# A change to a kernel

A Trainium2 kernel in raw Bass. Each change is traced through the code before it is run; then its result is given, and at the end why.

## The inputs

From the reference program:

~~~python
D_MODEL = 1024
BATCH = 1
SEQ = 256
DEPTH = 2
N_META = 16
BLOCK = 128
WINDOW = 128
HEAD_DIM = 64
N_Q_HEADS = D_MODEL // HEAD_DIM
N_KV_HEADS = 4
Q_PER_KV = N_Q_HEADS // N_KV_HEADS
QKV_DIM = (N_Q_HEADS + 2 * N_KV_HEADS) * HEAD_DIM
RWKV_HEAD = 64
RWKV_HEADS = D_MODEL // RWKV_HEAD
DECAY_LORA = max(32, int(round(1.8 * D_MODEL ** 0.5 / 32)) * 32)
AAA_LORA = max(32, int(round(1.8 * D_MODEL ** 0.5 / 32)) * 32)
GATE_LORA = max(32, int(round(0.6 * D_MODEL ** 0.8 / 32)) * 32)
N_MIX = 6
D_FF = 7 * D_MODEL // 2
N_EXPERTS = 8
TOP_K = 2
N_ATTN = (DEPTH + 1) // 2
N_RWKV = DEPTH // 2
NORM_EPS = 1e-5
GN_EPS = 64e-5
kernel_name = 'hybrid_swa_sink_rwkv7_moe_meta'
_drawn_inputs = setup_inputs
def setup_inputs(seed: int = 0) -> dict:
    key = jax.random.key(seed)
    ks = iter(jax.random.split(key, 48))
    nrm = lambda shape, scale: jax.random.normal(next(ks), shape, jnp.float32) * scale
    gain = lambda shape: 1.0 + nrm(shape, 0.02)
    D, F, E = D_MODEL, D_FF, N_EXPERTS
    NA, NR = N_ATTN, N_RWKV
    ND, NM = N_ATTN, N_RWKV
    return {
        'x': nrm((BATCH, SEQ, D), 1.0),
        'meta_tokens': nrm((N_META, D), 1.0),
        'mixer_norm': gain((DEPTH, D)),
        'ffn_norm': gain((DEPTH, D)),
        'attn_w_qkv': nrm((NA, D, QKV_DIM), D ** -0.5),
        'attn_q_norm': gain((NA, HEAD_DIM)),
        'attn_k_norm': gain((NA, HEAD_DIM)),
        'attn_sinks': nrm((NA, N_Q_HEADS), 0.5),
        'attn_w_o': nrm((NA, N_Q_HEADS * HEAD_DIM, D), (N_Q_HEADS * HEAD_DIM) ** -0.5),
        'rwkv_mix': jax.random.uniform(next(ks), (NR, N_MIX, D), jnp.float32),
        'rwkv_w0': jax.random.uniform(next(ks), (NR, D), jnp.float32, -2.0, 2.0),
        'rwkv_w1': nrm((NR, D, DECAY_LORA), D ** -0.5),
        'rwkv_w2': nrm((NR, DECAY_LORA, D), DECAY_LORA ** -0.5),
        'rwkv_a0': nrm((NR, D), 0.1),
        'rwkv_a1': nrm((NR, D, AAA_LORA), D ** -0.5),
        'rwkv_a2': nrm((NR, AAA_LORA, D), AAA_LORA ** -0.5),
        'rwkv_g1': nrm((NR, D, GATE_LORA), D ** -0.5),
        'rwkv_g2': nrm((NR, GATE_LORA, D), GATE_LORA ** -0.5),
        'rwkv_k_k': 0.85 + nrm((NR, D), 0.02),
        'rwkv_k_a': gain((NR, D)),
        'rwkv_r_k': nrm((NR, RWKV_HEADS, RWKV_HEAD), 0.1),
        'rwkv_w_r': nrm((NR, D, D), D ** -0.5),
        'rwkv_w_k': nrm((NR, D, D), D ** -0.5),
        'rwkv_w_v': nrm((NR, D, D), D ** -0.5),
        'rwkv_w_o': nrm((NR, D, D), D ** -0.5),
        'rwkv_gn_w': gain((NR, D)),
        'rwkv_gn_b': nrm((NR, D), 0.02),
        'ffn_w_gate': nrm((ND, D, F), D ** -0.5),
        'ffn_w_up': nrm((ND, D, F), D ** -0.5),
        'ffn_w_down': nrm((ND, F, D), F ** -0.5),
        'moe_router': nrm((NM, D, E), D ** -0.5),
        'moe_w_gate': nrm((NM, E, D, F), D ** -0.5),
        'moe_w_up': nrm((NM, E, D, F), D ** -0.5),
        'moe_w_down': nrm((NM, E, F, D), F ** -0.5),
    }
def setup_inputs(seed=0):
    import zlib
    import numpy as np
    out = dict(_drawn_inputs(seed))
    spreads = {}
    factors = {'attn_q_norm': 3.126,
     'attn_k_norm': 3.024,
     'attn_sinks': 25.624,
     'rwkv_k_k': 40.047,
     'rwkv_k_a': 2.688,
     'rwkv_gn_w': 2.906}
    for name, (base, spread) in spreads.items():
        noise = np.random.default_rng([zlib.crc32(name.encode()), seed]).standard_normal(out[name].shape)
        drawn = base * np.exp(spread * noise) if base else spread * noise
        out[name] = __import__('jax').numpy.asarray(drawn.astype(out[name].dtype))
    for name, factor in factors.items():
        out[name] = (out[name] * factor).astype(out[name].dtype)
    return out
~~~

## The kernel

This version passes the check below. Parts that the changes do not touch are left out, as marked.

~~~python
import math
from contextlib import ExitStack
import concourse.bass as bass
from concourse import mybir
F32 = mybir.dt.float32
F32R = mybir.dt.float32r
I32 = mybir.dt.int32
ALU = mybir.AluOpType
ACT = mybir.ActivationFunctionType
AX = mybir.AxisListType.X
P = 128
D = 1024
KC = D // P
META = 16
SEQ = 256
T = META + SEQ
HEADS, KVH, HD = 16, 4, 64
PAIRS = HEADS // 2
FF = 3584
BLK = 512
FB = FF // BLK
QB = BLK // P
EXPERTS = 8
EPS, GN_EPS = 1e-5, 64e-5
CH = 64
PAD = CH - META
NCH = (PAD + T) // CH
TP = NCH * CH
# ... lines 29 to 32 left out
class Own:
    def __init__(self, eng):
        self.eng, self.count, self.last = eng, {}, None
    def done(self, ins, sem):
        ins.then_inc(sem, 1)
        k = id(sem)
        self.count[k] = self.count.get(k, 0) + 1
        self.last = (sem, k)
        return ins
    def settle(self):
        sem, k = self.last
        self.eng.wait_ge(sem, self.count[k])
def build(nc, x, meta_tokens, mixer_norm, ffn_norm, attn_w_qkv, attn_q_norm, attn_k_norm, attn_sinks, attn_w_o,
# ... lines 46 to 49 left out
    with ctx:
        def sb(name, shape, dt=F32):
            return ctx.enter_context(nc.sbuf_tensor(name, shape, dt))
        def sem(name):
            return ctx.enter_context(nc.semaphore(name))
# ... lines 55 to 63 stand in the diff
        expno = sb("expno", [P, 2, EXPERTS])
        expno8 = sb("expno8", [P, 2, EXPERTS])
# ... lines 66 to 76 left out
        chunkdecay = sb("chunkdecay", [P, PAIRS, NCH])
        NEXT = EXPERTS + 1
        route = sb("route", [P, 16, 2, NEXT])
        rcol = sb("rcol", [P, 8, 2])
        ranks = sb("ranks", [P, 3, NEXT])
        npass_i = sb("npass_i", [P, 1], I32)
        normcol = sb("normcol", [P, 3, 2])
        ARENA = 50016
# ... lines 85 to 87 left out
        NRAW, NRING = 7, 4
        with nc.sbuf_tensor("under_raw", [P, RAW], F32), nc.sbuf_tensor("raw_w", [P, NRAW, HALF], F32) as raw_w, \
# ... lines 90 to 95 left out
        def area(off, *dims):
            n = 1
            for d in dims:
                n *= d
            assert off + n <= ARENA, (off, dims)
            v = arena[:, off:off + n]
            if len(dims) == 2:
                v = v.rearrange("p (a b) -> p a b", a=dims[0])
            elif len(dims) == 3:
                v = v.rearrange("p (a b c) -> p a b c", a=dims[0], b=dims[1])
            elif len(dims) == 4:
                v = v.rearrange("p (a b c d) -> p a b c d", a=dims[0], b=dims[1], c=dims[2])
            return v
        hT = area(0, KC, T)
        SLOT0 = KC * T
        SLOT = KC * BLK
        NSLOT = 6
# ... lines 113 to 115 left out
        UT = SLOT0 + NSLOT * SLOT
        uT = area(UT, KC, T + 1)
        A0 = UT + KC * (T + 1)
# ... lines 119 to 137 left out
        ARR = ARENA - (6 * PAIRS * TP + 2 * PAIRS * SEQ)
        r_a, kk_a, k_a, b_a, v_a, w_a = [area(ARR + n * PAIRS * TP, PAIRS, TP) for n in range(6)]
        g_a = area(ARR + 6 * PAIRS * TP, PAIRS, SEQ)
        bonus = area(ARR + 6 * PAIRS * TP + PAIRS * SEQ, PAIRS, SEQ)
        X4 = SLOT0 + 4 * SLOT
# ... lines 143 to 145 left out
        assert X4 + 6528 + 4 * T <= UT
        cum = area(A0, 2, TP)
# ... lines 148 to 162 stand in the diff
        assert UT + 2048 <= ARR
        utok = area(0, 2, D)
# ... lines 165 to 173 left out
        ps = ctx.enter_context(nc.psum_tensor("ps", [P, 8, 512], F32))
        QK = [0, 1, 2, 3, 8, 9, 10, 11, 4, 5, 6, 7]
        ld_x = [sem("ld_x0"), sem("ld_x1")]
# ... lines 177 to 184 stand in the diff
        qk_mm, qk_sq, qk_ss, qk_std, qk_n, v_mm, v_cp = [sem(n) for n in (
            "qk_mm", "qk_sq", "qk_ss", "qk_std", "qk_n", "v_mm", "v_cp")]
        sc_mm, sc_rd, sc_max, sc_exp, p_ok, pt_mm, pt_a, pt_d, pv_mm, o_cp = [sem(n) for n in (
            "sc_mm", "sc_rd", "sc_max", "sc_exp", "p_ok", "pt_mm", "pt_a", "pt_d", "pv_mm", "o_cp")]
        wo_mm, wo_add = sem("wo_mm"), sem("wo_add")
        gate_mm, up_mm, ffn_silu, ffn_mul, down_mm, down_q, down_add = [sem(n) for n in (
            "gate_mm", "up_mm", "ffn_silu", "ffn_mul", "down_mm", "down_q", "down_add")]
        xx_ok, mixk_ok = sem("xx_ok"), sem("mixk_ok")
        mix_ok, mix_used, lora_h, l2_mm, l2_ev, pr_mm, pr_ev = [sem(n) for n in (
            "mix_ok", "mix_used", "lora_h", "l2_mm", "l2_ev", "pr_mm", "pr_ev")]
# ... lines 195 to 204 stand in the diff
            "n4_ss", "n4_std", "utok_ok", "utT_mm", "utT_cp", "lg_mm", "lg_sub", "lg_exp", "mask_ok", "rank_mm", "npass_ok")]
        sel_ok, xg_mm, xg_hi, xg_ev, st_mm, st_ev = [sem(n) for n in ("sel_ok", "xg_mm", "xg_hi", "xg_ev", "st_mm", "st_ev")]
        raw_in = [sem(f"raw_in{n}") for n in range(NRAW)]
        w_hi, w_lo, w_used, et_hi = sem("w_hi"), sem("w_lo"), sem("w_used"), sem("et_hi")
        et_mm, e_silu, e_h, et_ev, ye_ev, es_mm, es_add = [sem(n) for n in (
            "et_mm", "e_silu", "e_h", "et_ev", "ye_ev", "es_mm", "es_add")]
        acc_done, out_sem = sem("acc_done"), sem("out_sem")
# ... lines 212 to 218 left out
        TURNS = EXPERTS // 2
        LATE = {0: (1, 0, 0), 1: (1, 2, 2), FB + 1: (0, 0, 4), FB + 2: (0, 2, 6)}
        AHEAD = 2
# ... lines 222 to 230 stand in the diff
                return w.rearrange("(k p) n -> p k n", p=P)[:, :, n * BLK:(n + 1) * BLK]
            def load(s, dst, src):
                sp.dma_start(dst, src).then_inc(slot_in[s], 16)
            wqkv, wo = attn_w_qkv[0], attn_w_o[0]
            wg, wu, wd = ffn_w_gate[0], ffn_w_up[0], ffn_w_down[0]
            for t in range(2):
                sp.dma_start(xtok[:, t, :], x[0, t * P:(t + 1) * P, :]).then_inc(ld_x[t], 16)
            sp.wait_ge(ld_par, 160)
# ... lines 239 to 273 left out
            for s, w, n, s_, used in ((0, rwkv_w_r, 0, pr_mm, 4), (1, rwkv_w_r, 1, pr_mm, 8), (2, rwkv_w_v, 0, mix_used, 3),
                                      (3, rwkv_w_v, 1, l2_mm, 24), (0, rwkv_w_o, 0, pr_mm, 12), (1, rwkv_w_o, 1, pr_mm, 16)):
                sp.wait_ge(s_, used)
# ... lines 277 to 280 left out
            def expert_tiles(i, it, a, b):
                for m in range(a, b):
                    (kind, q), h = TILES[m // 2], m % 2
                    e, f = 2 * i + q // FB, q % FB
                    sp.wait_ge(w_lo, it * NHALF + (m + 1))
                    if kind < 2:
                        dst = raw_w[:, m % NRAW, :].rearrange("p (k n) -> p k n", k=KC // 2)
                        src = (we_g, we_u)[kind][e, :, h * (KC // 2):(h + 1) * (KC // 2), f * BLK:(f + 1) * BLK]
                    else:
# ... lines 290 to 296 stand in the diff
            expert_tiles(0, TURNS, 0, AHEAD)
            sp.wait_ge(npass_ok, 1)
# ... lines 299 to 304 left out
            sp.wait_ge(acc_done, 1)
            sp.dma_start(out[0].rearrange("(t p) d -> p t d", p=P), acc).then_inc(out_sem, 16)
            sp.wait_ge(out_sem, 16)
        @block.gpsimd
        def _(pool):
            g = nc.gpsimd
            own = Own(pool)
            def one(ins, s_=pool_own):
                own.done(ins, s_)
                own.settle()
            def keep(v, pattern, base, mult, op=ALU.is_ge, fill=0.0):
                one(g.affine_select(out=v, in_=v, pattern=pattern, compare_op=op, fill=fill, base=base,
                                    channel_multiplier=mult))
            def fill(v, value):
                one(g.memset(v, value))
# ... lines 320 to 329 left out
            keep(attmask[:, SEG[2][0]:NSC], [[-1, META]], 0, 1, fill=NEG)
            fill(headones[:, :], 1.0)
# ... lines 332 to 353 stand in the diff
            keep(before[:, :], [[1, P]], -1, -1)
# ... lines 355 to 360 left out
            one(g.memset(kz[:, :, :, :], 0.0), kz_zero)
# ... lines 362 to 367 stand in the diff
            fill(th_w[HD:P, :], 0.0)
            fill(th_a[0:HD, :], 0.0)
            for lo in (32, 64, 96):
                fill(sg_b[lo:lo + 32, :], 0.0)
# ... lines 372 to 398 stand in the diff
            pe.wait_ge(ident_ok, 1)
# ... lines 400 to 473 left out
            for c in range(PAIRS):
# ... lines 475 to 479 left out
                for h in range(2):
                    p1, p2, p0 = [scores[:, b, h, o:o + n] for o, n in SEG]
                    hs = slice(h * P, (h + 1) * P)
# ... lines 483 to 594 left out
            for j in range(3 * KC):
# ... lines 596 to 607 left out
                last.then_inc(l2_mm, 1)
            pe.wait_ge(lora_h, 4)
            for j in range(KC, 3 * KC):
                project(j)
                if 12 <= j < 20:
# ... lines 613 to 706 stand in the diff
                        k = 4 * half + q
                        last = tr(ps[:, 2 * t + half, q * P:(q + 1) * P], hT[:, k, META + t * P:META + (t + 1) * P], ident[:, :])
                    last.then_inc(ht_mm, 1)
            for m in range(PAIRS):
                if m >= 4:
                    pe.wait_ge(gn_x, m - 3)
                mm(ps[:, 4 + m % 4, 0:SEQ], headones[:, :], w_a[:, m, CH:TP], start=True, stop=True).then_inc(gn_mm, 1)
# ... lines 714 to 776 left out
            with pe.Fori(0, n) as pas:
                first = pas * TURNS
# ... lines 779 to 854 left out
        def _(act):
# ... lines 856 to 927 left out
            def out_copy(c):
                act.wait_ge(pv_mm, c + 1)
                for h in range(2):
                    rows = slice(h * HD, (h + 1) * HD)
# ... lines 932 to 986 left out
            def decays(m):
                act.wait_ge(cum_ok, m + 1)
                if m >= 1:
                    act.wait_ge(dec_done, m)
# ... lines 991 to 994 left out
            for j in range(KC, 3 * KC):
                take(j)
                if 10 <= j < 18:
                    decays(j - 10)
# ... lines 999 to 1038 stand in the diff
                own.done(A(acc[:, t, half * 512:(half + 1) * 512], ps[:, b, :], ACT.Copy), ht_cp)
            for m in range(PAIRS):
# ... lines 1041 to 1074 left out
            with act.Fori(0, n) as pas:
                tokens(0, pas * (TURNS * 4 + 2))
                with act.Fori(0, TURNS) as i:
                    it = pas * TURNS + i
                    tables = it * 2 + pas
                    def made(n_):
# ... lines 1081 to 1102 left out
        def _(dve):
# ... lines 1104 to 1136 left out
            def head_norm(i):
# ... lines 1138 to 1144 left out
                else:
                    for h in range(2):
                        rows = slice(h * HD, (h + 1) * HD)
# ... lines 1148 to 1268 left out
            dve.wait_ge(pads_zero, 3)
            for m in range(PAIRS):
                dve.wait_ge(pr_ev, KC + 1 + m)
# ... lines 1272 to 1278 left out
                v.tensor_tensor(r_a[:, m, :], r_a[:, m, :], expo[:, 0, :], ALU.mult)
                v.tensor_copy(chunkdecay[:, m, :], expo[:, 0, :].rearrange("p (c i) -> p c i", c=NCH)[:, :, CH - 1])
# ... lines 1281 to 1363 stand in the diff
                o = w_a[:, m, CH:TP]
                own.done(v.scalar_tensor_tensor(o, ps[:, 4 + m % 4, 0:SEQ], -1.0 / HD, o, ALU.mult, ALU.add), gn_x)
# ... lines 1366 to 1396 left out
            wide = lambda n: rcol[:, n, :].unsqueeze(2).to_broadcast([P, 2, EXPERTS])
# ... lines 1398 to 1457 left out
            with dve.Fori(0, n) as pas:
# ... lines 1459 to 1496 left out
                            tokens(1, tables * 2 + 2)
# ... lines 1498 to 1505 stand in the diff
        'attn_w_o', 'rwkv_mix', 'rwkv_w0', 'rwkv_w1', 'rwkv_w2', 'rwkv_a0', 'rwkv_a1', 'rwkv_a2', 'rwkv_g1', 'rwkv_g2',
        'rwkv_k_k', 'rwkv_k_a', 'rwkv_r_k', 'rwkv_w_r', 'rwkv_w_k', 'rwkv_w_v', 'rwkv_w_o', 'rwkv_gn_w', 'rwkv_gn_b',
        'ffn_w_gate', 'ffn_w_up', 'ffn_w_down', 'moe_router', 'moe_w_gate', 'moe_w_up', 'moe_w_down']
def kernel(**inputs):
# ... lines 1510 to 1515 left out
    for name in _INS:
        a = _np.ascontiguousarray(inputs[name])
        arrays[f"in_{name}"] = a
        args.append(nc.dram_tensor(f"in_{name}", a.shape, _mybir.dt.from_np(a.dtype), kind="ExternalInput").ap())
    args.append(nc.dram_tensor("out_0", (1, SEQ, D), _mybir.dt.float32, kind="ExternalOutput").ap())
# ... lines 1521 to 1523 left out
~~~

## The check

Each version is built for the chip and then run in the instruction-level simulator with its race detector on. The run must end, and the outputs must be finite and agree with the reference within bounds. A version can fail by a data race, a semaphore race, a deadlock, NaN or inf, wrong values, a read of memory that it has not written, or a refusal by the build. The simulator fills memory that was never written with NaN and refuses most reads of bytes that still belong to an earlier tile. The race detector takes semaphore waits and drains, with what follows from them, as order. Queue order serves between TensorE's matmuls and transposes, except in the row-tile case below; on another engine it does not order a compute instruction's write after an earlier compute instruction's read, whatever the distance. It also counts as data races, when nothing orders them, two engines on one PSUM bank and 32-partition quadrant, reads included; two matmuls from different row tiles of one tiling mode into one bank and quadrant; and two Pool instructions in which different Q7 cores both read or both write the same 16 partitions, the cores being counted from each operand's start partition. A wait on an engine's compute instruction covers its earlier compute instructions. Most reads of SBUF or PSUM bytes last written under another tensor's name are refused, padding included.

## Change 1, to the kernel above

~~~diff
--- before.py
+++ after.py
@@ -55,9 +55,8 @@
         ident = sb("ident", [P, P])
         ones = sb("ones", [P, P])
         headones = sb("headones", [P, P])
-        levelmask = sb("levelmask", [P, 5, P])
-        level1T = sb("level1T", [P, P])
-        causal = sb("causal", [P, 2, P])
+        wide = sb("wide", [P, P])
+        mask64 = sb("mask64", [P, 9, CH])
         reset = sb("reset", [P, TP])
         slotno = sb("slotno", [P, P])
         before = sb("before", [P, P])
@@ -148,15 +147,21 @@
         expo = area(A0 + 2 * TP, 3, TP)
         assert A0 + 5 * TP <= ARR
         wk = SLOT0 + 2 * SLOT
-        ARt = area(X4 + 2176, PAIRS, 2, P)
-        Bt = area(UT - 1024, PAIRS, P)
-        Kt, Vt = area(UT, PAIRS, P), area(UT + 1024, PAIRS, P)
-        S = area(A0, PAIRS, P)
-        Bs, Ks, Vs, X, XT, Y = [area(wk + n * 1024, PAIRS, P) for n in range(6)]
-        NA = area(wk + 6144, PAIRS, 2, P)
-        KA = area(wk + 8192, PAIRS, 2, P)
-        RHS, U = [area(X4 + 4224 + n * 1024, PAIRS, P) for n in range(2)]
-        assert wk + 10240 <= X4 + 2176 and X4 + 4224 + 2048 <= UT - 1024 and X4 + 6528 <= UT - 1024
+        RA = area(ARR, 2, PAIRS, TP)
+        FIRST = PAIRS * CH
+        both = [None] + [(area(wk + FIRST + (2 * c - 2) * FIRST, 2, PAIRS, CH),
+                          area(X4 + 2560 + FIRST + (2 * c - 2) * FIRST, 2, PAIRS, CH)) for c in range(1, NCH)]
+        BAa = [area(wk, PAIRS, CH)] + [both[c][0][:, 1] for c in range(1, NCH)]
+        KAa = [area(X4 + 2560, PAIRS, CH)] + [both[c][1][:, 1] for c in range(1, NCH)]
+        Y = area(X4, NCH, PAIRS, CH)
+        Dg = area(X4, NCH - 1, PAIRS, CH)
+        X = area(X4 + 7168, PAIRS * NCH, CH)
+        XS = wk + 4608
+        XT = area(XS, PAIRS * NCH, CH)
+        RHS, U = [area(XS + 2560 + n * FIRST, PAIRS, CH) for n in range(2)]
+        S = [area(UT + 2176 + n * FIRST, PAIRS, CH) for n in range(2)]
+        Sd = area(UT + 2176 + 2 * FIRST, PAIRS, CH)
+        assert XS + 2560 + 2 * FIRST <= X4 and X4 + 7168 + 2560 <= UT + 2176 and UT + 2176 + 3 * FIRST <= ARR
         gn_std = area(UT, PAIRS, SEQ)
         gn_sq = area(ARR + 4096, PAIRS, SEQ)
         gainrow = area(ARR + 6144, D)
@@ -177,8 +182,8 @@
         ld_meta, ld_par, ld_small, ld_gain, ld_router = [sem(n) for n in (
             "ld_meta", "ld_par", "ld_small", "ld_gain", "ld_router")]
         slot_in = [sem(f"slot_in{s}") for s in range(NSLOT)]
-        pool_own, ident_ok, consts_ok, kw_ok, kz_zero, pads_zero, work_zero = [sem(n) for n in (
-            "pool_own", "ident_ok", "consts_ok", "kw_ok", "kz_zero", "pads_zero", "work_zero")]
+        pool_own, ident_ok, consts_ok, kw_ok, kz_zero, pads_zero, masks_ok = [sem(n) for n in (
+            "pool_own", "ident_ok", "consts_ok", "kw_ok", "kz_zero", "pads_zero", "masks_ok")]
         act_own, dve_own = sem("act_own"), sem("dve_own")
         in_tr, in_x, in_rest = sem("in_tr"), sem("in_x"), sem("in_rest")
         norm_sq, norm_ss, norm_std, norm_u = [sem(n) for n in ("norm_sq", "norm_ss", "norm_std", "norm_u")]
@@ -195,10 +200,10 @@
         kk_ok, kk_sq, kk_ss, kk_ev, kk_nrm, kk_done, rk_ok, rk_mm, rk_ev = [sem(n) for n in (
             "kk_ok", "kk_sq", "kk_ss", "kk_ev", "kk_nrm", "kk_done", "rk_ok", "rk_mm", "rk_ev")]
         cum_ok, dec_exp, dec_done = [sem(n) for n in ("cum_ok", "dec_exp", "dec_done")]
-        bd_ar, bd_b, bd_kv, ap_mm, ap_ev, tr_mm, tr_ev = [sem(n) for n in (
-            "bd_ar", "bd_b", "bd_kv", "ap_mm", "ap_ev", "tr_mm", "tr_ev")]
-        y_mm, y_ev, x_mm, x_ok, rhs_mm, rhs_ev, u_mm, u_ev, ot_mm, ot_ev, s_mm, s_ok, rec_own = [sem(n) for n in (
-            "y_mm", "y_ev", "x_mm", "x_ok", "rhs_mm", "rhs_ev", "u_mm", "u_ev", "ot_mm", "ot_ev", "s_mm", "s_ok", "rec_own")]
+        bonus_ok, dg_ok, grp_mm, grp_dve, grp_act, x0_ok, y_mm, y_ev, x_mm, x_act, xt_dve = [sem(n) for n in (
+            "bonus_ok", "dg_ok", "grp_mm", "grp_dve", "grp_act", "x0_ok", "y_mm", "y_ev", "x_mm", "x_act", "xt_dve")]
+        rhs_mm, rhs_ev, u_mm, u_ev, ot_mm, ot_ev, s_mm, s_ok, rank_next = [sem(n) for n in (
+            "rhs_mm", "rhs_ev", "u_mm", "u_ev", "ot_mm", "ot_ev", "s_mm", "s_ok", "rank_next")]
         ht_mm, ht_cp, gn_mm, gn_x, gn_sqd, gn_var, gn_sd, y_ok, wo2_mm, acc_ok = [sem(n) for n in (
             "ht_mm", "ht_cp", "gn_mm", "gn_x", "gn_sqd", "gn_var", "gn_sd", "y_ok", "wo2_mm", "acc_ok")]
         n4_ss, n4_std, utok_ok, utT_mm, utT_cp, lg_mm, lg_sub, lg_exp, mask_ok, rank_mm, npass_ok = [sem(n) for n in (
@@ -222,9 +227,28 @@
         SPLITS = [(2 * n + NRING, 2 * n + 2 + NRING) for n in range(len(TILES) - 2)] + [(0, 0), (NHALF, NHALF + AHEAD)]
         XQ = 5
         assert NHALF % NRAW == 0 and NHALF % NRING == 0
-        NLV = 5
-        NLV0 = 3
-        LESS = {"y": 4, "x": 4, "rec": 6}
+        NLV = [3] + [5] * (NCH - 1)
+        HROWS = [slice(h * CH, (h + 1) * CH) for h in range(2)]
+        def cs_(c):
+            return slice(c * CH, (c + 1) * CH)
+        G, EVICTED, n_dve, n_act = {}, [], 0, 0
+        for c in range(NCH):
+            for kind in ("BA", "KA", "TB", "TK", "TV"):
+                if c == NCH - 1 and kind in ("TB", "TK"):
+                    continue
+                for h in range(2 if c and kind in ("BA", "KA") else 1):
+                    G[kind, c, h] = len(EVICTED)
+                    n_dve, n_act = n_dve + (kind[1] == "A"), n_act + (kind[0] == "T")
+                    EVICTED.append((kind[0] == "T", n_act if kind[0] == "T" else n_dve))
+        NY, NX, NXT = {}, {}, {}
+        for l in range(max(NLV)):
+            for c in range(NCH):
+                if l < NLV[c]:
+                    NY[l, c] = NX[l, c] = len(NY)
+                    if l < NLV[c] - 1:
+                        NXT[l, c] = len(NXT)
+        LEVELS = sorted(NY)
+        X_OF = {NX[lc]: lc for lc in LEVELS}
         @block.sync
         def _(sp):
             def cols(w, n):
@@ -290,7 +314,7 @@
                         dst = raw_w[:, m % NRAW, :].rearrange("p (k n) -> p k n", k=QB // 2)
                         src = we_d[e, f, :, h * (QB // 2):(h + 1) * (QB // 2), :]
                     sp.dma_start(dst, src).then_inc(raw_in[m % NRAW], 16)
-            sp.wait_ge(ot_ev, 4 * (NCH - 1) + 1)
+            sp.wait_ge(ot_ev, 2 * (NCH - 1))
             sp.dma_start(gainrow, ffn_norm[1:2, :].to_broadcast([P, D])).then_inc(ld_gain, 16)
             with sp.Fori(0, TURNS) as i:
                 expert_tiles(i, i, 0, NHALF)
@@ -332,22 +356,6 @@
             hv = headones[:, :].rearrange("p (h i) -> p h i", h=2)
             keep(hv, [[-CH, 2], [0, CH]], 0, 1)
             keep(hv, [[CH, 2], [0, CH]], CH - 1, -1)
-            for j in range(2):
-                v = causal[:, j, :].rearrange("p (h i) -> p h i", h=2)
-                fill(v, 1.0)
-                keep(v, [[-CH, 2], [0, CH]], 0, 1)
-                keep(v, [[CH, 2], [1, CH]], j - 1, -1)
-            fill(levelmask[:, :, :], 0.0)
-            for l in range(2, 7):
-                b = 1 << (l - 1)
-                v = levelmask[:, l - 2, :].rearrange("p (j x i) -> p j x i", x=2, i=b)[:, :, 0, :]
-                fill(v, 1.0)
-                keep(v, [[-2 * b, P // (2 * b)], [0, b]], -b, 1)
-                keep(v, [[2 * b, P // (2 * b)], [0, b]], 2 * b - 1, -1)
-            fill(level1T[:, :], 0.0)
-            v = level1T[:, :].rearrange("p (j x) -> p j x", x=2)[:, :, 1]
-            fill(v, 1.0)
-            keep(v, [[-2, P // 2]], 0, 1, op=ALU.is_equal)
             fill(reset[:, :], 1.0)
             fill(reset[:, :].rearrange("p (c i) -> p c i", c=NCH)[:, :, 0], 0.0)
             fill(before[:, :], 1.0)
@@ -362,6 +370,34 @@
             pool.wait_ge(slot_in[2], 16)
             for h in range(2):
                 one(g.tensor_copy(wkdup[:, :, :, h, :], slot_k[2][:, :, 0:256].rearrange("p k (g d) -> p k g d", g=KVH)), kw_ok)
+            def compact(n):
+                for rows in HROWS:
+                    one(g.tensor_copy(mask64[rows, n, :], wide[rows, rows]))
+            def unit():
+                keep(wide[:, :], [[-1, P]], 0, 1, op=ALU.not_equal, fill=1.0)
+            wv = wide[:, :].rearrange("p (h i) -> p h i", h=2)
+            for j in range(2):
+                fill(wide[:, :], 1.0)
+                keep(wv, [[-CH, 2], [0, CH]], 0, 1)
+                keep(wv, [[CH, 2], [1, CH]], -j, -1)
+                compact(j)
+            for l in range(2, 7):
+                b = 1 << (l - 1)
+                fill(wide[:, :], 0.0)
+                v = wide[:, :].rearrange("p (j x i) -> p j x i", x=2, i=b)[:, :, 0, :]
+                fill(v, 1.0)
+                keep(v, [[-2 * b, P // (2 * b)], [0, b]], -b, 1)
+                keep(v, [[2 * b, P // (2 * b)], [0, b]], 2 * b - 1, -1)
+                unit()
+                compact(l)
+            fill(wide[:, :], 0.0)
+            v = wide[:, :].rearrange("p (j x) -> p j x", x=2)[:, :, 1]
+            fill(v, 1.0)
+            keep(v, [[-2, P // 2]], 0, 1, op=ALU.is_equal)
+            unit()
+            compact(7)
+            for rows in HROWS:
+                one(g.tensor_copy(mask64[rows, 8, :], ident[rows, rows]), masks_ok)
             pool.wait_ge(norm_u, 3 * KC)
             for arr in (r_a, kk_a, k_a, b_a, v_a, w_a):
                 fill(arr[:, :, 0:PAD], 0.0)
@@ -372,27 +408,6 @@
             pool.wait_ge(down_mm, 7)
             for lo in (32, 64, 96):
                 one(g.memset(slot[3][lo:lo + 32, 2 * D:3 * D], 0.0), pads_zero)
-            pool.wait_ge(l2_mm, 24)
-            one(g.memset(Bt[:, :, :], 0.0), work_zero)
-            pool.wait_ge(mix_ok, 5)
-            for v in (Kt[:, :, :], Vt[:, :, :]):
-                one(g.memset(v, 0.0), work_zero)
-            pool.wait_ge(pr_mm, 16)
-            one(g.memset(ARt[:, :, :, :], 0.0), work_zero)
-            def blocks(c, n):
-                dst, src = ((Kt, k_a), (Vt, v_a))[n]
-                for h in range(2):
-                    rows = slice(h * CH, (h + 1) * CH)
-                    g.tensor_copy(dst[rows, :, rows], src[rows, :, bass.ds(c * CH, CH)]).then_inc(bd_kv, 1)
-                    pool.wait_ge(bd_kv, c * 4 + (2 * n + h + 1))
-            pool.wait_ge(dec_done, PAIRS)
-            blocks(0, 0)
-            pool.wait_ge(pr_ev, 24)
-            blocks(0, 1)
-            with pool.Fori(1, NCH) as c:
-                pool.wait_ge(tr_mm, 6 * c)
-                blocks(c, 0)
-                blocks(c, 1)
         @block.tensor
         def _(pe):
             mm, tr = nc.tensor.matmul, nc.tensor.transpose
@@ -613,94 +628,129 @@
                     if j == 12:
                         pe.wait_ge(l2_ev, 24)
                     per_head(j - 12, v_a, rk_ok, rk_mm, rk_ev)
-            pe.wait_ge(work_zero, 4)
+            def group(kind, c, h):
+                g = G[kind, c, h]
+                if g >= 8:
+                    by_act, n = EVICTED[g - 8]
+                    pe.wait_ge(grp_act if by_act else grp_dve, n)
+                return g % 8
+            def products(kind, c):
+                left = b_a if kind == "BA" else k_a
+                for h in range(2 if c else 1):
+                    b = group(kind, c, h)
+                    for p in range(4 * h, 4 * h + 4) if c else range(PAIRS):
+                        for rows in HROWS:
+                            if c:
+                                o = ps[rows, b, (p % 4) * P:(p % 4 + 1) * P].rearrange("p (a b) -> p a b", a=2)
+                                last = mm(o, left[rows, p, cs_(c)], RA[rows, :, p, cs_(c)], start=True, stop=True)
+                            else:
+                                last = mm(ps[rows, b, p * CH:(p + 1) * CH], left[rows, p, cs_(c)], kk_a[rows, p, cs_(c)],
+                                          start=True, stop=True)
+                    last.then_inc(grp_mm, 1)
+            def turned(kind, c):
+                src = {"TB": b_a, "TK": k_a, "TV": v_a}[kind]
+                b = group(kind, c, 0)
+                for p in range(PAIRS):
+                    for rows in HROWS:
+                        unit = mask64[rows, 8, :] if kind == "TV" else Dg[rows, c, p, :]
+                        last = mm(ps[rows, b, p * CH:(p + 1) * CH], src[rows, p, cs_(c)], unit, start=True, stop=True)
+                last.then_inc(grp_mm, 1)
+            pe.wait_ge(dec_done, PAIRS)
             pe.wait_ge(pr_ev, 24)
             pe.wait_ge(rk_ev, PAIRS)
-            def chunk(c, first=False, last_=False):
-                n = 128 if first else 256
-                less = {k: 0 if first else v for k, v in LESS.items()}
-                pe.wait_ge(bd_ar, c + 1)
-                pe.wait_ge(bd_b, c + 1)
-                if not first:
-                    pe.wait_ge(ot_ev, c * 4 + (1 - 4))
+            pe.wait_ge(dg_ok, 1)
+            for c in range(NCH):
+                products("BA", c)
+                products("KA", c)
+                if c < NCH - 1:
+                    turned("TB", c)
+                    turned("TK", c)
+                turned("TV", c)
+            pe.wait_ge(grp_dve, n_dve)
+            pe.wait_ge(grp_act, n_act)
+            def level_y(l, c):
+                n = NY[l, c]
+                if n >= 4:
+                    pe.wait_ge(y_ev, n - 3)
+                if l:
+                    pe.wait_ge(x_act, NX[l - 1, c] + 1)
+                else:
+                    pe.wait_ge(x0_ok, c + 1)
+                for p in range(PAIRS):
+                    for rows in HROWS:
+                        last = mm(ps[rows, n % 4, p * CH:(p + 1) * CH], BAa[c][rows, p, :], X[rows, c * PAIRS + p, :],
+                                  start=True, stop=True)
+                last.then_inc(y_mm, 1)
+            def level_x(l, c):
+                n = NX[l, c]
+                if n >= 4:
+                    pe.wait_ge(x_act, n - 3)
+                    if X_OF[n - 4] in NXT:
+                        pe.wait_ge(xt_dve, NXT[X_OF[n - 4]] + 1)
+                pe.wait_ge(y_ev, NY[l, c] + 1)
+                if l:
+                    pe.wait_ge(xt_dve, NXT[l - 1, c] + 1)
+                for p in range(PAIRS):
+                    for rows in HROWS:
+                        o = ps[rows, 4 + n % 4, p * CH:(p + 1) * CH]
+                        x_, y_ = XT[rows, c * PAIRS + p, :], Y[rows, c, p, :]
+                        last = mm(o, y_, x_, start=True, stop=True) if l == NLV[c] - 1 else mm(o, x_, y_, start=True, stop=True)
+                last.then_inc(x_mm, 1)
+            for l in range(max(NLV)):
+                for c in range(NCH):
+                    if l < NLV[c]:
+                        level_y(l, c)
+                for c in range(NCH):
+                    if l < NLV[c]:
+                        level_x(l, c)
+            for c in range(NCH):
                 for h in range(2):
-                    for p in range(4):
-                        o = (p % 2) * 256
-                        last = mm(ps[:, 4 * h + p // 2, o:o + n], Bt[:, 4 * h + p, :],
-                                  ARt[:, 4 * h + p, :, :].rearrange("p a b -> p (a b)")[:, 0:n], start=True, stop=True)
-                    last.then_inc(ap_mm, 1)
-                pe.wait_ge(bd_kv, c * 4 + 2)
-                if not first:
-                    pe.wait_ge(s_ok, c * 2)
+                    if c:
+                        pe.wait_ge(s_ok, c * 2 + h - 1)
+                    for p in range(4 * h, 4 * h + 4):
+                        o = [ps[rows, h, (p % 4) * CH:(p % 4 + 1) * CH] for rows in HROWS]
+                        for e, rows in enumerate(HROWS):
+                            last = mm(o[e], KAa[c][rows, p, :], v_a[rows, p, cs_(c)], start=True, stop=(c == 0))
+                        if c:
+                            for e, rows in enumerate(HROWS):
+                                last = mm(o[e], kk_a[rows, p, cs_(c)], S[(c - 1) % 2][rows, p, :], start=False, stop=True)
+                    last.then_inc(rhs_mm, 1)
+                pe.wait_ge(x_act, NX[NLV[c] - 1, c] + 1)
                 for h in range(2):
-                    for p in range(4):
-                        o = (p % 2) * 256
-                        last = mm(ps[:, 4 * h + 2 + p // 2, o:o + n], Kt[:, 4 * h + p, :],
-                                  ARt[:, 4 * h + p, :, :].rearrange("p a b -> p (a b)")[:, 0:n], start=True, stop=True)
-                    last.then_inc(ap_mm, 1)
-                for j, src in enumerate((Bt, Kt, Vt)):
+                    pe.wait_ge(rhs_ev, c * 2 + h + 1)
+                    for p in range(4 * h, 4 * h + 4):
+                        for rows in HROWS:
+                            last = mm(ps[rows, 2 + h, (p % 4) * CH:(p % 4 + 1) * CH], XT[rows, c * PAIRS + p, :], RHS[rows, p, :],
+                                      start=True, stop=True)
+                    last.then_inc(u_mm, 1)
+                if c == 0:
+                    pe.wait_ge(x_act, len(NX))
+                    pe.wait_ge(xt_dve, len(NXT))
+                if c < NCH - 1:
                     for h in range(2):
-                        if last_ and j < 2:
-                            continue
-                        pe.wait_ge(ap_ev, c * 4 + (1 + h if j < 2 else 3 + h))
-                        if j == 2:
-                            pe.wait_ge(bd_kv, c * 4 + 4)
-                        for p in range(4):
-                            last = tr(ps[:, 4 * h + j, p * P:(p + 1) * P], src[:, 4 * h + p, :], ident[:, :])
-                        last.then_inc(tr_mm, 1)
-                for h in range(2):
-                    pe.wait_ge(tr_ev, c * 6 + ((1 if last_ else 5) + h))
-                    for p in range(4 * h, 4 * h + 4):
-                        o = ps[:, 4 * h + 1, (p % 4) * P:(p % 4 + 1) * P]
-                        if not first:
-                            mm(o, ARt[:, p, 0, :], S[:, p, :], start=True, stop=False)
-                        last = mm(o, KA[:, p, 0, :], Vs[:, p, :], start=first, stop=True)
-                    last.then_inc(rhs_mm, 1)
-                levels = NLV0 if first else NLV
-                for l in range(levels):
+                        pe.wait_ge(u_ev, c * 2 + h + 1)
+                        for p in range(4 * h, 4 * h + 4):
+                            o = [ps[rows, 4 + h, (p % 4) * CH:(p % 4 + 1) * CH] for rows in HROWS]
+                            for e, rows in enumerate(HROWS):
+                                mm(o[e], b_a[rows, p, cs_(c)], U[rows, p, :], start=True, stop=False)
+                            for e, rows in enumerate(HROWS):
+                                last = mm(o[e], k_a[rows, p, cs_(c)], v_a[rows, p, cs_(c)], start=False, stop=True)
+                        last.then_inc(s_mm, 1)
+                if c:
                     for h in range(2):
-                        pe.wait_ge(x_ok, c * 12 + (2 * l + h + 1 - less["x"]))
+                        pe.wait_ge(u_ev, c * 2 + h + 1)
+                        if c >= 2:
+                            pe.wait_ge(ot_ev, (c - 2) * 2 + h + 1)
                         for p in range(4 * h, 4 * h + 4):
-                            last = mm(ps[:, 4 * h + 3, (p % 4) * P:(p % 4 + 1) * P], NA[:, p, 0, :], X[:, p, :],
-                                      start=True, stop=True)
-                        last.then_inc(y_mm, 1)
-                    for h in range(2):
-                        pe.wait_ge(y_ev, c * 10 + (2 * l + h + 1 - less["y"]))
-                        for p in range(4 * h, 4 * h + 4):
-                            o = ps[:, 4 * h, (p % 4) * P:(p % 4 + 1) * P]
-                            if l < levels - 1:
-                                last = mm(o, XT[:, p, :], Y[:, p, :], start=True, stop=True)
-                            else:
-                                last = mm(o, Y[:, p, :], XT[:, p, :], start=True, stop=True)
-                        last.then_inc(x_mm, 1)
-                for h in range(2):
-                    pe.wait_ge(x_ok, c * 12 + (2 * levels + h + 1 - less["x"]))
-                    pe.wait_ge(rhs_ev, c * 2 + (h + 1))
-                    for p in range(4 * h, 4 * h + 4):
-                        last = mm(ps[:, 4 * h + 2, (p % 4) * P:(p % 4 + 1) * P], XT[:, p, :], RHS[:, p, :], start=True, stop=True)
-                    last.then_inc(u_mm, 1)
-                for h in range(2):
-                    pe.wait_ge(u_ev, c * 2 + (h + 1))
-                    if first:
-                        continue
-                    for p in range(4 * h, 4 * h + 4):
-                        o = ps[:, 4 * h + 1, (p % 4) * P:(p % 4 + 1) * P]
-                        mm(o, S[:, p, :], ARt[:, p, 1, :], start=True, stop=False)
-                        mm(o, U[:, p, :], NA[:, p, 1, :], start=False, stop=False)
-                        last = mm(o, Vs[:, p, :], KA[:, p, 1, :], start=False, stop=True)
-                    last.then_inc(ot_mm, 1)
-                if not last_:
-                    for h in range(2):
-                        for p in range(4 * h, 4 * h + 4):
-                            o = ps[:, 4 * h + 3, (p % 4) * P:(p % 4 + 1) * P]
-                            mm(o, Bs[:, p, :], U[:, p, :], start=True, stop=False)
-                            last = mm(o, Ks[:, p, :], Vs[:, p, :], start=False, stop=True)
-                        last.then_inc(s_mm, 1)
-            chunk(0, first=True)
-            with pe.Fori(1, NCH - 1) as c:
-                chunk(c)
-            chunk(NCH - 1, last_=True)
-            pe.wait_ge(ot_ev, 4 * (NCH - 1) + 1)
+                            o = [ps[rows, 6 + h, (p % 4) * CH:(p % 4 + 1) * CH] for rows in HROWS]
+                            for e, rows in enumerate(HROWS):
+                                mm(o[e], S[(c - 1) % 2][rows, p, :], r_a[rows, p, cs_(c)], start=True, stop=False)
+                            for e, rows in enumerate(HROWS):
+                                mm(o[e], U[rows, p, :], both[c][0][rows, 0, p, :], start=False, stop=False)
+                            for e, rows in enumerate(HROWS):
+                                last = mm(o[e], v_a[rows, p, cs_(c)], both[c][1][rows, 0, p, :], start=False, stop=True)
+                        last.then_inc(ot_mm, 1)
+            pe.wait_ge(ot_ev, 2 * (NCH - 1))
             for t in range(2):
                 for half in range(2):
                     for q in range(4):
@@ -999,40 +1049,29 @@
                 if 13 <= j < 21:
                     act.wait_ge(rk_mm, j - 12)
                     own.done(A(bonus[:, j - 13, :], ps[:, 4 + (j - 13) % 4, META:T], ACT.Copy), rk_ev)
-            act.wait_ge(work_zero, 4)
-            act.wait_ge(dec_done, PAIRS)
-            act.sem_inc(ot_ev, 1)
-            def removals_b(c):
+            act.wait_ge(bonus_ok, 1)
+            for c in range(NCH):
+                for kind, dst in (("TB", b_a), ("TK", k_a), ("TV", v_a)):
+                    if c == NCH - 1 and kind != "TV":
+                        continue
+                    g = G[kind, c, 0]
+                    act.wait_ge(grp_mm, g + 1)
+                    A(dst[:, :, cs_(c)], ps[:, g % 8, :].rearrange("p (a b) -> p a b", a=PAIRS), ACT.Copy).then_inc(grp_act, 1)
+            for l, c in LEVELS:
+                n = NX[l, c]
+                act.wait_ge(x_mm, n + 1)
+                A((XT if l == NLV[c] - 1 else X)[:, c * PAIRS:(c + 1) * PAIRS, :],
+                  ps[:, 4 + n % 4, :].rearrange("p (a b) -> p a b", a=PAIRS), ACT.Copy).then_inc(x_act, 1)
+            def quad(b):
+                return ps[:, b, 0:4 * CH].rearrange("p (a b) -> p a b", a=4)
+            for c in range(NCH):
                 for h in range(2):
-                    rows = slice(h * CH, (h + 1) * CH)
-                    last = A(Bt[rows, :, rows], b_a[rows, :, bass.ds(c * CH, CH)], ACT.Copy)
-                last.then_inc(bd_b, 1)
-            def evict(made, n, b, dst, h, evicted):
-                act.wait_ge(made, n)
-                A(dst[:, 4 * h:4 * h + 4, :], ps[:, 4 * h + b, :].rearrange("p (a b) -> p a b", a=4), ACT.Copy)\
-                    .then_inc(evicted, 1)
-            def chunk(c, first=False, last_=False):
-                for n, dst in enumerate((Vs,) if last_ else (Bs, Ks, Vs)):
+                    act.wait_ge(rhs_mm, c * 2 + h + 1)
+                    A(RHS[:, 4 * h:4 * h + 4, :], quad(h), ACT.Copy).then_inc(rhs_ev, 1)
+                if c:
                     for h in range(2):
-                        evict(tr_mm, c * 6 + (2 * n + h + 1), 2 if last_ else n, dst, h, tr_ev)
-                if not last_:
-                    removals_b(c + 1)
-                for made, b, dst, evicted in ((rhs_mm, 1, RHS, rhs_ev), (u_mm, 2, U, u_ev)):
-                    for h in range(2):
-                        evict(made, c * 2 + (h + 1), b, dst, h, evicted)
-                if first:
-                    return
-                for h in range(2):
-                    act.wait_ge(ot_mm, c * 2 + (h + 1 - 2))
-                    for e in range(2):
-                        rows = slice(e * CH, (e + 1) * CH)
-                        A(w_a[rows, 4 * h:4 * h + 4, bass.ds(c * CH, CH)],
-                          ps[rows, 4 * h + 1, :].rearrange("p (a b) -> p a b", a=4)[:, :, rows], ACT.Copy).then_inc(ot_ev, 1)
-            removals_b(0)
-            chunk(0, first=True)
-            with act.Fori(1, NCH - 1) as c:
-                chunk(c)
-            chunk(NCH - 1, last_=True)
+                        act.wait_ge(ot_mm, (c - 1) * 2 + h + 1)
+                        A(w_a[:, 4 * h:4 * h + 4, cs_(c)], quad(6 + h), ACT.Copy).then_inc(ot_ev, 1)
             for b in range(4):
                 act.wait_ge(ht_mm, b + 1)
                 t, half = b // 2, b % 2
@@ -1281,83 +1320,72 @@
                 v.tensor_tensor(b_a[:, m, :], b_a[:, m, :], expo[:, 1, :], ALU.mult)
                 v.tensor_tensor(k_a[:, m, :], k_a[:, m, :], expo[:, 1, :], ALU.mult)
                 own.done(v.scalar_tensor_tensor(kk_a[:, m, :], kk_a[:, m, :], -1.0, expo[:, 2, :], ALU.mult, ALU.mult), dec_done)
-            bc = lambda m_: m_.unsqueeze(1).to_broadcast([P, 4, P])
-            halves = [slice(4 * h, 4 * h + 4) for h in range(2)]
-            def removals_receptances(c):
-                for src, j in ((kk_a, 0), (r_a, 1)):
-                    for h in range(2):
-                        rows = slice(h * CH, (h + 1) * CH)
-                        last = v.tensor_copy(ARt[rows, :, j, rows], src[rows, :, bass.ds(c * CH, CH)])
-                last.then_inc(bd_ar, 1)
-            def chunk(c, first=False, last_=False):
-                less = {k: 0 if first else n for k, n in LESS.items()}
-                for n in range(4):
-                    dst, h = (NA, KA)[n // 2], n % 2
-                    w = P if first else 2 * P
-                    dve.wait_ge(ap_mm, c * 4 + (n + 1))
-                    for q in range(2):
-                        last = v.tensor_tensor(
-                            dst[:, 4 * h + 2 * q:4 * h + 2 * q + 2, :, :].rearrange("p a b c -> p a (b c)")[:, :, 0:w],
-                            ps[:, 4 * h + 2 * (n // 2) + q, :].rearrange("p (a b) -> p a b", a=2)[:, :, 0:w],
-                            causal[:, :, :].rearrange("p b c -> p (b c)")[:, 0:w].unsqueeze(1).to_broadcast([P, 2, w]), ALU.mult)
-                    last.then_inc(ap_ev, 1)
-                dve.wait_ge(ap_ev, c * 4 + 4)
-                for hs in halves:
-                    last = v.tensor_tensor(XT[:, hs, :], NA[:, hs, 0, :], bc(level1T[:, :]), ALU.mult)
-                last.then_inc(rec_own, 1)
-                dve.wait_ge(rec_own, c * 12 + (1 - less["rec"]))
-                for hs in halves:
-                    last = v.tensor_tensor(XT[:, hs, :], XT[:, hs, :], bc(ident[:, :]), ALU.add)
-                last.then_inc(rec_own, 1)
-                dve.wait_ge(rec_own, c * 12 + (2 - less["rec"]))
-                for hs in halves:
-                    v.transpose(X[:, hs, :].rearrange("p a b -> p (a b)"), XT[:, hs, :].rearrange("p a b -> p (a b)"))\
-                        .then_inc(x_ok, 1)
-                levels = NLV0 if first else NLV
-                for l in range(levels):
-                    for h, hs in enumerate(halves):
-                        dve.wait_ge(y_mm, c * 10 + (2 * l + h + 1 - less["y"]))
-                        v.tensor_tensor(Y[:, hs, :], ps[:, 4 * h + 3, :].rearrange("p (a b) -> p a b", a=4),
-                                        bc(levelmask[:, l, :]), ALU.mult).then_inc(y_ev, 1)
-                    for h, hs in enumerate(halves):
-                        dve.wait_ge(x_mm, c * 10 + (2 * l + h + 1 - less["y"]))
-                        b = ps[:, 4 * h, :].rearrange("p (a b) -> p a b", a=4)
-                        if l < levels - 1:
-                            v.tensor_tensor(X[:, hs, :], X[:, hs, :], b, ALU.add).then_inc(rec_own, 1)
-                            dve.wait_ge(rec_own, c * 12 + (3 + 2 * l + h - less["rec"]))
-                            v.transpose(XT[:, hs, :].rearrange("p a b -> p (a b)"), X[:, hs, :].rearrange("p a b -> p (a b)"))\
-                                .then_inc(x_ok, 1)
-                        else:
-                            v.tensor_tensor(XT[:, hs, :], XT[:, hs, :], b, ALU.add).then_inc(x_ok, 1)
-                if last_:
-                    return
-                if first:
-                    dve.wait_ge(rhs_mm, 2)
-                else:
-                    dve.wait_ge(ot_mm, c * 2 + (2 - 2))
-                removals_receptances(c + 1)
-                for h, hs in enumerate(halves):
-                    new = ps[:, 4 * h + 3, :].rearrange("p (a b) -> p a b", a=4)
-                    decay = chunkdecay[:, hs, bass.ds(c, 1)].to_broadcast([P, 4, P])
-                    dve.wait_ge(s_mm, c * 2 + (h + 1))
-                    if first:
-                        v.tensor_tensor(S[:, hs, :], new, decay, ALU.mult).then_inc(s_ok, 1)
-                        continue
-                    v.tensor_tensor(S[:, hs, :], S[:, hs, :], new, ALU.add).then_inc(rec_own, 1)
-                    dve.wait_ge(rec_own, c * 12 + (11 + h - less["rec"]))
-                    v.tensor_tensor(S[:, hs, :], S[:, hs, :], decay, ALU.mult).then_inc(s_ok, 1)
-            dve.wait_ge(work_zero, 4)
+            def over(n, k):
+                return mask64[:, n, :].unsqueeze(1).to_broadcast([P, k, CH])
+            dve.wait_ge(masks_ok, 2)
             dve.wait_ge(dec_done, PAIRS)
-            removals_receptances(0)
+            for c in range(NCH - 1):
+                last = v.tensor_tensor(Dg[:, c, :, :], over(8, PAIRS), chunkdecay[:, :, c:c + 1].to_broadcast([P, PAIRS, CH]), ALU.mult)
+            last.then_inc(dg_ok, 1)
             for m in range(PAIRS):
                 dve.wait_ge(rk_ev, m + 1)
                 dve.wait_ge(pr_ev, 2 * KC + 1 + m)
-                own.done(v.tensor_tensor(bonus[:, m, :], bonus[:, m, :], v_a[:, m, CH:TP], ALU.mult), dve_own)
-            own.settle()
-            chunk(0, first=True)
-            with dve.Fori(1, NCH - 1) as c:
-                chunk(c)
-            chunk(NCH - 1, last_=True)
+                last = v.tensor_tensor(bonus[:, m, :], bonus[:, m, :], v_a[:, m, CH:TP], ALU.mult)
+            last.then_inc(bonus_ok, 1)
+            causal = mask64[:, 0:2, :].unsqueeze(1).to_broadcast([P, 4, 2, CH])
+            for c in range(NCH):
+                for n, kind in enumerate(("BA", "KA")):
+                    for h in range(2 if c else 1):
+                        g = G[kind, c, h]
+                        dve.wait_ge(grp_mm, g + 1)
+                        if c:
+                            own.done(v.tensor_tensor(both[c][n][:, :, 4 * h:4 * h + 4, :].rearrange("p x q i -> p q x i"),
+                                                     ps[:, g % 8, :].rearrange("p (q x i) -> p q x i", q=4, x=2), causal, ALU.mult),
+                                     grp_dve)
+                        else:
+                            own.done(v.tensor_tensor((BAa, KAa)[n][0], ps[:, g % 8, :].rearrange("p (q i) -> p q i", q=PAIRS),
+                                                     over(1, PAIRS), ALU.mult), grp_dve)
+                    if n == 0:
+                        own.settle()
+                        own.done(v.tensor_tensor(BAa[c], BAa[c], over(8, PAIRS), ALU.add), dve_own)
+                cc = slice(c * PAIRS, (c + 1) * PAIRS)
+                dve.wait_ge(dve_own, own.count[id(dve_own)])
+                own.done(v.tensor_tensor(XT[:, cc, :], BAa[c], over(7, PAIRS), ALU.mult), dve_own)
+                own.settle()
+                v.transpose(X[:, cc, :].rearrange("p a b -> p (a b)"), XT[:, cc, :].rearrange("p a b -> p (a b)")).then_inc(x0_ok, 1)
+            for l in range(max(NLV)):
+                for c in range(NCH):
+                    if l < NLV[c]:
+                        n = NY[l, c]
+                        dve.wait_ge(y_mm, n + 1)
+                        v.tensor_tensor(Y[:, c, :, :], ps[:, n % 4, :].rearrange("p (a b) -> p a b", a=PAIRS),
+                                        over(2 + l, PAIRS), ALU.mult).then_inc(y_ev, 1)
+                for c in range(NCH):
+                    if l < NLV[c] - 1:
+                        n = NX[l, c]
+                        dve.wait_ge(x_mm, n + 1)
+                        v.transpose(XT[:, c * PAIRS:(c + 1) * PAIRS, :].rearrange("p a b -> p (a b)"), ps[:, 4 + n % 4, :])\
+                            .then_inc(xt_dve, 1)
+            def quad(b):
+                return ps[:, b, 0:4 * CH].rearrange("p (a b) -> p a b", a=4)
+            for c in range(NCH):
+                for h in range(2):
+                    dve.wait_ge(u_mm, c * 2 + h + 1)
+                    v.tensor_copy(U[:, 4 * h:4 * h + 4, :], quad(2 + h)).then_inc(u_ev, 1)
+                if c == NCH - 1:
+                    break
+                if c:
+                    dve.wait_ge(s_ok, c * 2)
+                    own.done(v.tensor_tensor(Sd[:, :, :], S[(c - 1) % 2][:, :, :],
+                                             chunkdecay[:, :, c:c + 1].to_broadcast([P, PAIRS, CH]), ALU.mult), dve_own)
+                    own.settle()
+                for h in range(2):
+                    hs = slice(4 * h, 4 * h + 4)
+                    dve.wait_ge(s_mm, c * 2 + h + 1)
+                    if c:
+                        v.tensor_tensor(S[c % 2][:, hs, :], Sd[:, hs, :], quad(4 + h), ALU.add).then_inc(s_ok, 1)
+                    else:
+                        v.tensor_copy(S[0][:, hs, :], quad(4 + h)).then_inc(s_ok, 1)
             dve.sem_inc(w_lo, NRAW)
             for m in range(PAIRS):
                 dve.wait_ge(gn_mm, m + 1)
@@ -1498,8 +1526,8 @@
                 turns = pas * TURNS + TURNS
                 for o in range(4):
                     collect(o, turns * 8 + pas * 4 + (o + 1))
-                v.tensor_scalar(ranks[:, 0:2, :], ranks[:, 0:2, :], -float(P), None, ALU.add).then_inc(rec_own, 1)
-                dve.wait_ge(rec_own, pas + (12 * NCH - LESS["rec"] - 2 + 1))
+                v.tensor_scalar(ranks[:, 0:2, :], ranks[:, 0:2, :], -float(P), None, ALU.add).then_inc(rank_next, 1)
+                dve.wait_ge(rank_next, pas + 1)
                 dve.wait_ge(es_add, turns * 8 + pas * 4 + 5)
             dve.sem_inc(acc_done, 1)
 _INS = ['x', 'meta_tokens', 'mixer_norm', 'ffn_norm', 'attn_w_qkv', 'attn_q_norm', 'attn_k_norm', 'attn_sinks',
~~~

### Trace

1. The diff, hunk by hunk.
- SBUF: `levelmask`, `level1T`, `causal` give way to `wide` [128,128] and `mask64` [128,9,64].
- Arena: new views `RA`, `both`, `BAa`, `KAa`, `Y`, `Dg`, `X`, `XT`, `RHS`, `U`, `S[0..1]`, `Sd`.
- Semaphores: `work_zero` becomes `masks_ok`; new `grp_*`, `x_act`, `xt_dve`, `x0_ok`, `dg_ok`, `bonus_ok`, `rank_next`.
- Tables `G`, `EVICTED`, `NY`, `NX`, `NXT`.
- SP: `ot_ev` wait becomes 8.
- Pool: masks rebuilt through `wide`; zeroing and `blocks` removed.
- TensorE: 64-row matmuls per `HROWS`, in group, level and recurrence phases, banks 0 to 7.
- ScalarE: evicts T groups, level products, `RHS`, `w_a`.
- VectorE: `Dg`, `bonus`, masked products, `Y`, transposes out of PSUM, `U`, `S`.
- `rank_next` replaces `rec_own`.

2. Arena numbers, in floats. T=272, NCH=5, TP=320, SLOT0=2176, SLOT=4096, `wk`=10368, `X4`=18560, UT=26752, A0=28936, ARR=50016-19456=30560. `BAa`/`both[c][0]` cover 10368..14976, `XT` 14976..17536, `RHS` and `U` 17536..18560. `Y` covers 18560..21120 and aliases `Dg` (18560..20608). `KAa`/`both[c][1]` cover 21120..25728, `X` 25728..28288, `S` and `Sd` 28928..30464. The assert holds: 18560<=18560, 28288<=28928, 30464<=30560. All are views of `arena`, so no change of name arises. SBUF changes from 1024 to 704 floats of masks, a decrease.

3. Pool. Every new instruction goes through `one`, which settles, so each Pool instruction waits for the one before. `compact` reads and writes from the same start partition. `masks_ok` reaches 2 and VectorE waits for 2; TensorE is covered by `dg_ok`.

4. Group numbering. Chunk 0 has BA, KA, TB, TK, TV as g=0..4. Chunk 1 has g=5..11, chunk 2 g=12..18, chunk 3 g=19..25, chunk 4 g=26..30. So n_dve=2+16=18 and n_act=13. Does bank reuse race? `group` waits on `EVICTED[g-8]`: g=8 waits `grp_dve`>=1 (BA0), g=10 waits `grp_act`>=1 (TB0), g=30 waits for g=22. Each group has one reader engine. The two `rows` matmuls are different row tiles, but write partitions 0-63 and 64-127, so different quadrants of the bank. Successive groups keep the pairing of row tile and quadrant, which closes the row-tile rule.

5. In-place overwrite of `b_a`, `k_a`, `v_a` by ScalarE. `act.wait_ge(grp_mm, g + 1)` covers all earlier TensorE reads of that chunk's columns, and later groups read other chunks or other arrays. VectorE's `bonus` read of `v_a` is covered by `act.wait_ge(bonus_ok, 1)`. `Y` over `Dg`: the first `Y` write waits `y_mm`>=1, issued after all T groups on TensorE, and the `Dg` write completed before `dg_ok`. Ordered.

6. Level numbering. NLV=[3,5,5,5,5]. Level 0 has n=0..4, level 1 n=5..9, level 2 n=10..14, level 3 (c=1..4) n=15..18, level 4 n=19..22. `NXT`: level 0 gives 0..4, level 1 gives 5..9, level 2 (c=1..4) 10..13, level 3 14..17.

7. Can the level phase deadlock? TensorE issues y0..y4, then x0..x4. y4 waits `y_ev`>=1, given after `y_mm`>=1 once VectorE has finished its five `x0_ok` transposes, which need only `grp_mm`. x4 waits `x_act`>=1 and `xt_dve`>=1; VectorE gives the latter after all five `Y` evictions, whose y matmuls are already issued. y5 waits `x_act`>=1 and `y_ev`>=2. No cycle appears.

8. Who reads the x banks? For (l=0, c=0), n=0, TensorE writes `ps[rows, 4, ...]` on all 128 partitions and increments `x_mm` to 1. ScalarE then runs:
`act.wait_ge(x_mm, n + 1)`
`A((XT if l == NLV[c] - 1 else X)[...], ps[:, 4 + n % 4, :]..., ACT.Copy).then_inc(x_act, 1)`.
VectorE, for `l < NLV[c] - 1`, runs:
`dve.wait_ge(x_mm, n + 1)`
`v.transpose(XT[...], ps[:, 4 + n % 4, :]).then_inc(xt_dve, 1)`.
Both read bank 4, partitions 0..127, all four quadrants.

9. Does anything order these two reads? ScalarE's waits before its copy are `bonus_ok`, `grp_mm` and `x_mm`>=1. `x_mm`=1 follows TensorE's waits on `grp_dve`, `x0_ok` and `y_ev`>=1, all from VectorE instructions earlier than the transpose. `xt_dve`>=1 is first awaited by TensorE in `level_x(0, 4)`, which reaches ScalarE only through `x_mm`>=5. So the copy is not after the transpose.
In the other direction, VectorE's waits before the transpose are `y_mm`>=1..5 and `x_mm`>=1. In level 0 `level_y` waits on `x0_ok` and `y_ev` only; `x_act` is first awaited in `level_x(0, 4)`. VectorE itself never waits on `x_act`. So the transpose is not after the copy.
The pair is unordered on every schedule. The check counts two engines on one bank and quadrant as a race, reads included, and the Trainium skill, page "PSUM — Partial Sum Buffer", states that a ScalarE read with a VectorE read of one bank and quadrant raises the collision error. The pattern repeats for n=1 (bank 5), and for the later non-final levels, for example n=15 on bank 7.

10. Build legality of the same transpose. Its source is fp32 PSUM, one PSUM input, 128 partitions by 512 columns, both multiples of 32. The Trainium skill, page "DMA: Bandwidth & Descriptors", lists the VectorE transpose as SBUF to SBUF in a table of alternatives, without stating a refusal for a PSUM source. A refusal by the build stays possible and is not shown by printed lines. The new matmuls have operands starting at 0 or 64 together, outputs at most 128 columns inside one bank. VectorE's new two-SBUF-input instructions all start at partition 0.

11. Earlier accesses on VectorE. The `Dg` writes over 18560.. follow `dec_done`>=8; the earlier users of that range stand in lines left out. In `BAa[c] + over(8)` a settle on `grp_dve` precedes it, and `dve.wait_ge(dve_own, ...)` precedes the `XT` product. The first `XT` transpose from PSUM overwrites what the `x0_ok` transpose read; `x0_ok`>=1 reaches it through `y_mm`>=1.

12. Recurrence phase, briefly. The c=0 `rhs` group writes bank 0, last used by y20 (n=20); TensorE waited `y_ev`>=23 in `level_x(4, 4)`. For c=1, bank h is reused after `rhs_ev`>=h+1 was awaited in chunk 0. In each group `start=True` for pair p comes after pair p-1 finished accumulating, so cleared bits harm nothing. Banks 4 and 5 wait `x_act`>=23 and `xt_dve`>=18. `ot_ev` ends at 8, matching SP and TensorE. `S[0]` at 28928 overlaps old `cum`/`expo`, behind `dec_done`. `rank_next` counts pas+1 per pass. These come after step 9 in time.

13. Weighing. Layout, counts and cycles close. The double read of bank 4 by ScalarE and VectorE at `x_mm`=1 has no ordering on any schedule and is met in level 0, before any output is compared. A build refusal of the PSUM-source transpose or of another new operand would come earlier but is only possible. The forecast is a PSUM bank conflict reported as a data race.

Verdict before the run: it fails with a data race (chance of passing: 4 in 100).

### Result

The version failed with a data race.

~~~text
PsumBankConflict: PSUM bank conflict (core 0): Activation READ(ps) and the earlier DVE READ(ps) both use PSUM bank 4, partitions 0-31, and nothing orders them: the earlier instruction is DVE instruction #445 and engine Activation is only synchronized with DVE instructions through #440.
Prior Instruction I-8613 : DVE StreamTranspose wait:S[x_mm]>=1 out=[dt.float32@arena_set+14976:[[50016, 128], [1, 512]]] in=[dt.float32@ps_set+2048:[[4096, 128], [1, 512]]]  update:S[xt_dve]++1
Current Instruction I-7093 : ACT Activation wait:S[x_mm]>=1 out=[dt.float32@arena_set+25728:[[50016, 128], [1, 512]]] in=[dt.float32@ps_set+2048:[[4096, 128], [1, 512]], 0, 1, 0] func=ActivationFunctionType.Copy  update:S[x_act]++1
~~~

## Trying a fix

Steps 8 and 9 found this. `ps_set+2048` is bank 4; `arena_set+14976` and `arena_set+25728` are `XT` and `X` of chunk 0. DVE #445 is the transpose after the five `Y` products, #440 to #444. `x_act` must order every such pair.

~~~diff
--- before.py
+++ after.py
@@ -1365,4 +1365,5 @@
                         n = NX[l, c]
                         dve.wait_ge(x_mm, n + 1)
+                        dve.wait_ge(x_act, n + 1)
                         v.transpose(XT[:, c * PAIRS:(c + 1) * PAIRS, :].rearrange("p a b -> p (a b)"), ps[:, 4 + n % 4, :])\
                             .then_inc(xt_dve, 1)
~~~

ScalarE copies in `LEVELS` order, so `x_act` at n + 1 means that product n has been read before VectorE reads its bank. That copy waits only for `x_mm`, so no cycle arises, and TensorE already waits for both readers before reusing a bank. The recurrence banks have one reader each and their counts close. Left over are a fault in arena reuse against left-out lines, and wrong values from the rewritten masks or chunk algebra, which no run has yet compared. Chance of passing: 77 in 100.

The patched version passed the check.

The pass confirms that this one wait closes the race; the patched version was not run on a chip. It cures the fault: the two reads of a bank can no longer overlap, and that overlap is what it gives up. "`x_act` must order every such pair" is too strong: ScalarE could instead wait on `xt_dve` before its copy, or VectorE could transpose `X` in SBUF after `x_act`.

## Why change 1 failed

The rule comes from the message and agrees with the Trainium skill, page "PSUM — Partial Sum Buffer": two engines must not use one bank and quadrant at once, reads included. The earlier kernel had VectorE alone read this product.

A chip would be harmed where the reads overlap: that page reports a collision error with status 1004 and mostly wrong data for colliding readers (not run for this kernel).

The trace in hindsight. Steps 8 and 9 decided it. Step 12 is false in "`S[0]` at 28928 overlaps old `cum`/`expo`": `S[0]` spans 28928..29440 and `expo` starts at 29576, so it reaches `cum` (from 28936) but not `expo`. The doubt of step 10 is settled: the build accepted the transpose from PSUM, and the patched version keeps it. Step 11 rested on left-out lines for earlier users of 18560 onward; the patched version keeps the `Dg` writes unchanged and passes. The trace named no second fault, and the run showed none.

To carry over. When a change has two engines evacuate one matmul result, check whether both access the same PSUM bank and quadrant, and whether anything orders the two accesses: waits of both on TensorE alone do not. Such accesses need an order between them, or the second engine can read the first one's SBUF copy, after a wait for that copy.
